# A change to a kernel

A Trainium2 kernel in Tile. Each change is traced through the code before it is run; then its result is given, and at the end why.

## The inputs

From the reference program:

~~~python
D_MODEL = 1024
BATCH = 1
SEQ = 512
DEPTH = 2
HEAD_DIM = 64
NA_HEADS = 8
DIFF_HEADS = 4
GQA_Q_HEADS = 8
GQA_KV_HEADS = 2
BRANCH_WIDTH = 512
N_BRANCHES = 3
D_FF = 2816
GRID_W = 64
NA_WIN_ROWS = 8
NA_WIN_COLS = 16
WINDOW = 128
BLOCK = 128
T5_BUCKETS = 32
T5_MAX_DIST = 128
T5_HEADS = DIFF_HEADS + GQA_Q_HEADS
NEG_INF = -1e30
EPS = 1e-6
PROJ_SPLITS = (
    NA_HEADS * HEAD_DIM, NA_HEADS * HEAD_DIM, NA_HEADS * HEAD_DIM,
    DIFF_HEADS * 2 * HEAD_DIM, DIFF_HEADS * 2 * HEAD_DIM, DIFF_HEADS * 2 * HEAD_DIM,
    GQA_Q_HEADS * HEAD_DIM, GQA_KV_HEADS * HEAD_DIM, GQA_KV_HEADS * HEAD_DIM,
)
W_IN_COLS = sum(PROJ_SPLITS)
PROJ_OFFSETS = tuple(sum(PROJ_SPLITS[:i + 1]) for i in range(len(PROJ_SPLITS) - 1))
kernel_name = "hybrid_parallel_gated_encoder"
_drawn_inputs = setup_inputs
def setup_inputs(seed: int = 0) -> dict:
    key = jax.random.key(seed)
    ks = jax.random.split(key, 16)
    def nrm(k, shape, scale):
        return jax.random.normal(k, shape, jnp.float32) * scale
    return {
        "x": nrm(ks[0], (BATCH, SEQ, D_MODEL), 1.0),
        "w_in": nrm(ks[1], (DEPTH, D_MODEL, W_IN_COLS), D_MODEL ** -0.5),
        "w_branch": nrm(ks[2], (DEPTH, N_BRANCHES, BRANCH_WIDTH, D_MODEL), BRANCH_WIDTH ** -0.5),
        "w_gate": nrm(ks[3], (DEPTH, D_MODEL, N_BRANCHES * D_MODEL), D_MODEL ** -0.5),
        "b_gate": nrm(ks[4], (DEPTH, N_BRANCHES * D_MODEL), 0.02),
        "w_o": nrm(ks[5], (DEPTH, D_MODEL, D_MODEL), D_MODEL ** -0.5),
        "norm_g": 1.0 + nrm(ks[6], (DEPTH, 3, D_MODEL), 0.02),
        "final_g": 1.0 + nrm(ks[7], (D_MODEL,), 0.02),
        "ffn_w_gate": nrm(ks[8], (DEPTH, 2, D_MODEL, D_FF), D_MODEL ** -0.5),
        "ffn_w_up": nrm(ks[9], (DEPTH, 2, D_MODEL, D_FF), D_MODEL ** -0.5),
        "ffn_w_down": nrm(ks[10], (DEPTH, 2, D_FF, D_MODEL), D_FF ** -0.5),
        "na_rpb": nrm(ks[11], (DEPTH, NA_HEADS, 2 * NA_WIN_ROWS - 1, 2 * NA_WIN_COLS - 1), 0.1),
        "diff_lambda": nrm(ks[12], (DEPTH, 4, HEAD_DIM), 0.1),
        "diff_subln_g": 1.0 + nrm(ks[13], (DEPTH, 2 * HEAD_DIM), 0.02),
        "gqa_sink": nrm(ks[14], (DEPTH, GQA_Q_HEADS), 0.5),
        "rel_bias_table": nrm(ks[15], (T5_BUCKETS, T5_HEADS), 0.1),
    }
def setup_inputs(seed=0):
    import zlib
    import numpy as np
    out = dict(_drawn_inputs(seed))
    spreads = {}
    factors = {'b_gate': 8.0,
     'final_g': 2.855,
     'na_rpb': 6.242,
     'diff_lambda': 2.699,
     'diff_subln_g': 4.578,
     'gqa_sink': 8.0}
    for name, (base, spread) in spreads.items():
        noise = np.random.default_rng([zlib.crc32(name.encode()), seed]).standard_normal(out[name].shape)
        drawn = base * np.exp(spread * noise) if base else spread * noise
        out[name] = __import__('jax').numpy.asarray(drawn.astype(out[name].dtype))
    for name, factor in factors.items():
        out[name] = (out[name] * factor).astype(out[name].dtype)
    return out
~~~

## The kernel

This version passes the check below. Parts that the changes do not touch are left out, as marked.

~~~python
import math
from contextlib import ExitStack
import numpy as np
import concourse.bass as bass
import concourse.tile as tile
from concourse import mybir
from concourse.masks import make_identity
from concourse._compat import with_exitstack
F32 = mybir.dt.float32
F32R = mybir.dt.float32r
AF = mybir.ActivationFunctionType
ALU = mybir.AluOpType
P = 128
S = 512
D = 1024
KC = D // P
DEPTH = 2
FF = 2816
MF = FF // P
GRID = 64
ROWS = S // GRID
H = S // 2
NEG = 1e30
BIG = 3e38
# ... lines 25 to 32 stand in the diff
    const = ctx.enter_context(tc.tile_pool(name="const", bufs=1))
    xpool = ctx.enter_context(tc.tile_pool(name="xpool", bufs=1))
    wpool = ctx.enter_context(tc.tile_pool(name="wpool", bufs=4))
    work = ctx.enter_context(tc.tile_pool(name="work", bufs=4))
    small = ctx.enter_context(tc.tile_pool(name="small", bufs=6))
    dram = ctx.enter_context(tc.tile_pool(name="dram", bufs=1, space=bass.MemoryType.DRAM))
    psum = ctx.enter_context(tc.tile_pool(name="psum", bufs=1, space=bass.MemoryType.PSUM))
# ... lines 40 to 47 stand in the diff
        residual[m] = dram.tile([P, S], F32, tag=f"d_x{step}_{m}", name="d_x")
        nc.gpsimd.dma_start(residual[m], t)
    ng = const.tile([P, DEPTH * 3 * KC], F32, tag="ng", name="ng")
    nc.scalar.dma_start(ng, a["norm_g"])
# ... lines 52 to 58 left out
    def weights(src, width=1024):
        raw = wpool.tile([P, 1024], F32, tag="raw", name="raw", bufs=3)
        hi = wpool.tile([P, 1024], F32R, tag="whi", name="whi")
        lo = wpool.tile([P, 1024], F32R, tag="wlo", name="wlo")
        for c in range(0, src.shape[-1], width):
            w = slice(c, min(c + width, src.shape[-1]))
            nc.sync.dma_start(raw[:, w], src[:, w])
            nc.scalar.copy(hi[:, w], raw[:, w])
            nc.vector.tensor_tensor(out=lo[:, w], in0=raw[:, w], in1=f(hi[:, w]), op=ALU.subtract)
        return hi, lo
    def parted(src, dst=None):
        hi = wpool.tile([P, 1024], F32R, tag="whi", name="whi")
        lo = wpool.tile([P, 1024], F32R, tag="wlo", name="wlo")
        nc.scalar.copy(hi, src)
        nc.vector.tensor_tensor(out=lo, in0=src, in1=f(hi), op=ALU.subtract)
        return hi, lo
    def mm_tile():
        return psum.tile([P, S], F32, tag="mm", name="mm", bufs=3)
    def st_tile():
        return psum.tile([P, S], F32, tag="t", name="st", bufs=2)
    def product(ps, wparts, xhi, xlo):
        n = len(wparts)
        for k, (wh, wl) in enumerate(wparts):
            nc.tensor.matmul(ps, wh, xhi[k], start=k == 0, stop=False)
            nc.tensor.matmul(ps, wh, xlo[k], start=False, stop=False)
        for k, (wh, wl) in enumerate(wparts):
            nc.tensor.matmul(ps, wl, xhi[k], start=False, stop=k == n - 1)
    def cols(w, n, width=P):
        return [(w[0][:, i * width : (i + 1) * width], w[1][:, i * width : (i + 1) * width]) for i in range(n)]
    def split(src, pool, tag, bufs=None):
        hi = pool.tile([P, S], F32R, tag=tag, name=tag, bufs=bufs)
        nc.scalar.copy(hi, src)
        lo = pool.tile([P, S], F32R, tag=tag, name=tag, bufs=bufs)
        nc.vector.tensor_tensor(out=lo, in0=src, in1=f(hi), op=ALU.subtract)
        return hi, lo
    class Norm:
# ... lines 95 to 100 left out
        def parts(self, k, xk):
            g = self.gain[:, k : k + 1]
            hi = xpool.tile([P, S], F32R, tag=f"h{k}", name=f"h{k}")
            nc.scalar.activation(hi, xk, AF.Copy, scale=g)
            lo = xpool.tile([P, S], F32R, tag=f"l{k}", name=f"l{k}")
# ... lines 106 to 115 left out
        def sums(self):
# ... lines 117 to 119 left out
        def finish(self):
            pb = spread(self.rs)
            rb = work.tile([P, S], F32, tag="rb", name="rb", bufs=1)
            nc.scalar.copy(rb, pb)
            self.rb = rb
    def rstd(sq, scale, rt, rs):
        ps = st_tile()
# ... lines 127 to 139 left out
    def reversed_view(t, last, dims):
        return bass.AP(tensor=t.tensor, offset=t.offset + last, ap=[list(t.ap[0]), *[[-s, n] for s, n in dims]])
    hot = []
    tab = small.tile([32, 36], F32, tag="tab", name="tab", bufs=1)
    def table_loads(fp):
        nc.gpsimd.memset(tab, 0.0)
        hot.extend(fp.tile([32, 512], F32, tag="g", name="hot", bufs=GBUFS) for _ in range(2))
# ... lines 147 to 150 left out
    def position_tables(fp):
        for i in range(2):
            ps = st_tile()
            nc.tensor.matmul(ps[0:36, :], tab, hot[i], start=True, stop=True)
            td = fp.tile([36, 512], F32, tag="g", name="td", bufs=GBUFS)
# ... lines 156 to 159 left out
                nc.gpsimd.dma_start(d_gqa[:, 0:256], td[0:8, 256:512])
            else:
                nc.vector.memset(td[0:8, 128:256], NEG)
                nc.gpsimd.dma_start(d_gqa[:, 256:512], td[0:8, 0:256])
    own = []
    mask = small.tile([P, 3, 32], F32, tag="mask", name="mask", bufs=1)
    small.tile([P, 48], F32, tag="pad", name="pad", bufs=1)
    def small_loads():
        nc.gpsimd.dma_start(mask, a["na_mask"])
        for l in range(DEPTH):
            bg = small.tile([P, 24], F32, tag=f"bg{l}", name="bg", bufs=1)
            nc.gpsimd.dma_start(bg, a["b_gate"][l])
            sg = small.tile([P, 1], F32, tag=f"sg{l}", name="sg", bufs=1)
            nc.gpsimd.dma_start(sg, a["subln_g"][l])
            sink = small.tile([P, 8], F32, tag=f"sink{l}", name="sink", bufs=1)
            nc.gpsimd.dma_start(sink, a["gqa_sink"][l : l + 1, :].to_broadcast([P, 8]))
            lq = work.tile([P, 2, 2, 64], F32, tag="x", name="lq", bufs=2)
            nc.gpsimd.dma_start(
                lq.rearrange("p a b d -> p (a b d)"), a["diff_lambda"][l : l + 1, :].to_broadcast([P, 256])
            )
            own.append([bg, sg, sink, lq])
    def small_values(fp):
        for l in range(DEPTH):
            bg, sg, sink, lq = own[l]
# ... lines 184 to 188 left out
            lp = fp.tile([P, 2, 64], F32, tag="g", name="lp", bufs=GBUFS)
            nc.vector.tensor_tensor(out=lp, in0=lq[:, :, 0, :], in1=lq[:, :, 1, :], op=ALU.mult)
# ... lines 191 to 193 left out
            nlam = small.tile([P, 1], F32, tag=f"nlam{l}", name="nlam", bufs=1)
            nc.vector.tensor_tensor(out=nlam, in0=ls[:, 1:2], in1=ls[:, 0:1], op=ALU.subtract)
            nc.vector.tensor_scalar_add(nlam, nlam, -lam_init)
            own[l] = bg, sg, sink, nsink, nlam
    def advance(m, ps, rb, fp, nxt):
        t = x_tile(m)
        room = quarters(fp)
        d, sq = [room[:, n : n + 2, :].rearrange("p a c -> p (a c)") for n in (0, 2)]
        nc.vector.scalar_tensor_tensor(out=d, in0=ps, scalar=0.5, in1=rb, op0=ALU.mult, op1=ALU.mult)
        nc.vector.tensor_tensor(out=t, in0=d, in1=t, op=ALU.add)
        x_keep(m, t, nxt.step)
        nxt.chunk(m, t, lambda: sq)
    def ffn(l, i, h, nxt=None):
        with tc.tile_pool(name="ffn", bufs=1) as fp:
# ... lines 208 to 214 stand in the diff
            for m in range(2 if first else 0, MF):
# ... lines 216 to 224 stand in the diff
                wu = weights(a["w_gu"][l, i, m, 1])
                pg = mm_tile()
                product(pg, cols(wg, KC), h.hi, h.lo)
                if m == 0:
                    h.sums()
                pu = mm_tile()
# ... lines 231 to 245 stand in the diff
                for c in range(0, MF, 8):
                    n = min(8, MF - c)
                    parts.append((c, n, cols(weights(a["w_down"][l, i, m, :, c * P : (c + n) * P]), n)))
                ps = mm_tile()
                for c, n, w in parts:
                    for k in range(n):
                        nc.tensor.matmul(ps, w[k][0], ghi[c + k], start=c + k == 0, stop=False)
                        nc.tensor.matmul(ps, w[k][0], glo[c + k], start=False, stop=False)
                    for k in range(n):
                        nc.tensor.matmul(ps, w[k][1], ghi[c + k], start=False, stop=c + k == MF - 1)
                advance(m, ps, h.rb, fp, nxt)
# ... lines 257 to 264 stand in the diff
        t = quarters(fp).rearrange("p a c -> p (a c)")
        gn, un = t[:, 0:S], t[:, S : 2 * S]
        nc.vector.tensor_tensor(out=gn, in0=pg, in1=h.rb, op=ALU.mult)
        nc.scalar.activation(gn, gn, AF.Silu)
        nc.vector.tensor_tensor(out=un, in0=pu, in1=gn, op=ALU.mult)
        keep(fp, un, ghi, glo)
    class Sides:
        def __init__(self, fp, h, p, xs):
            e, o = p, 4 + p
            t = []
            for k in (e, o):
                x = xs[k]
                if x is None:
                    x = x_tile(k)
# ... lines 279 to 317 stand in the diff
            wh, wl = w
            for k, (bh, bl) in enumerate(b):
                nc.tensor.matmul(ps, wh[k], bh, start=start and k == 0, stop=False, skip_group_check=True)
                nc.tensor.matmul(ps, wh[k], bl, start=False, stop=False, skip_group_check=True)
            for k, (bh, bl) in enumerate(b):
                nc.tensor.matmul(ps, wl[k], bh, start=False, stop=stop and k == 3, skip_group_check=True)
        def side(n):
            return [s.t[n - 1] for s in sides]
        pa = mm_tile().rearrange("p (a c) -> p a c", a=2)
        pr = psum.tile([P, 2, H], F32, tag="s", name="pr", bufs=2)
        pv = psum.tile([P, 2, H], F32, tag="t", name="pv", bufs=2)
# ... lines 329 to 351 stand in the diff
            (wpool.tile([P, 1024], F32R, tag="whi", name="whi"), wpool.tile([P, 1024], F32R, tag="wlo", name="wlo"))
            for _ in range(4)
        ]
        ps = [mm_tile(), mm_tile(), mm_tile(), psum.tile([P, S], F32, tag="av", name="av", bufs=1)]
        xs = [None] * KC
        raws = [wpool.tile([P, 1024], F32, tag="raw", name="raw", bufs=3) for _ in range(3)]
        raws.append(fp.tile([P, 1024], F32, tag="sum", name="raw4", bufs=2))
        def load(k, queue):
            xs[k] = fp.tile([P, S], F32, tag="g", name="xf", bufs=GBUFS)
            queue.dma_start(xs[k], a["xT"][k])
        def fetch(n, w, queue):
            queue.dma_start(raws[n][:, w], a["w_gu"][l, i, n // 2, n % 2][:, w])
        def part(n, w):
            (hi, lo), raw = ws[n], raws[n]
            nc.scalar.copy(hi[:, w], raw[:, w])
            nc.vector.tensor_tensor(out=lo[:, w], in0=raw[:, w], in1=f(hi[:, w]), op=ALU.subtract)
        pairs = [slice(k * P, (k + 2) * P) for k in range(0, KC, 2)]
        for j, w in enumerate(pairs):
# ... lines 370 to 376 left out
        for k in range(KC):
            h.parts(k, xs[k])
            if k % 2 == 0:
                for n in range(4):
                    part(n, pairs[k // 2])
            for n in range(4):
                wk = slice(k * P, (k + 1) * P)
                nc.tensor.matmul(ps[n], ws[n][0][:, wk], h.hi[k], start=k == 0, stop=False)
                nc.tensor.matmul(ps[n], ws[n][0][:, wk], h.lo[k], start=False, stop=False)
        table_loads(fp)
        small_loads()
        for k in range(KC):
            h.square(k, xs[k], lambda: fp.tile([P, S], F32, tag="g", name="sq", bufs=GBUFS))
        for n in range(4):
            for k in range(KC):
                wk = slice(k * P, (k + 1) * P)
                nc.tensor.matmul(ps[n], ws[n][1][:, wk], h.hi[k], start=False, stop=k == KC - 1)
            if n == 1:
                h.sums()
            if n == 2:
                h.finish()
        gated(h, fp, ps[0], ps[1], ghi, glo)
# ... lines 399 to 407 stand in the diff
        pt = psum.tile([P, 4, P], F32, tag="t", name="t", bufs=2)
        for j in range(4):
# ... lines 410 to 416 stand in the diff
        ss = small.tile([P, 8], F32, tag="ss", name="ss", bufs=1)
        rs = small.tile([P, 8], F32, tag="rsf", name="rs", bufs=1)
        hr = rs[:, 4:8]
        nc.vector.tensor_scalar_mul(hr, h.rs[:, 0:4], 0.5)
        def rows(t, e):
            return at(out, 16 * t * D + e, [[D, 16], [GRID * D, ROWS], [1, half]])
        def chunk(c, e):
            return cols(weights(a["w_last"][e, c]), 2, half)
        def add(ps, w, c, t):
            ts = slice(t * P, (t + 1) * P)
            for k, (wh, wl) in enumerate(w):
                g, n = 2 * c + k, MF - 1
                nc.tensor.matmul(ps, ghi[g][:, ts], wh, start=g == 0, stop=False)
                nc.tensor.matmul(ps, glo[g][:, ts], wh, start=False, stop=False)
                nc.tensor.matmul(ps, ghi[g][:, ts], wl, start=False, stop=g == n)
        def advanced(ps, t, e):
            x = xt[t][e]
            nc.vector.scalar_tensor_tensor(out=x, in0=ps, scalar=hr[:, t : t + 1], in1=x, op0=ALU.mult, op1=ALU.add)
# ... lines 435 to 437 left out
        n = MF // 2
        ps = [psum.tile([P, half], F32, tag=g, name=g, bufs=b) for g, b in (("mm", 3), ("mm", 3), ("mm", 3), ("av", 1))]
        for c in range(n):
# ... lines 441 to 446 stand in the diff
            nc.vector.tensor_scalar(pre[:, t : t + 1], ss[:, 2 * t : 2 * t + 1], 1.0 / D, EPS, op0=ALU.mult, op1=ALU.add)
            nc.vector.tensor_tensor(out=x, in0=x, in1=fg[:, :half], op=ALU.mult)
        ps = [psum.tile([P, half], F32, tag=g, name=g, bufs=b) for g, b in (("s", 2), ("s", 2), ("t", 2), ("t", 2))]
        for c in range(n - 4):
            w = chunk(c, 1)
            for t in range(4):
                add(ps[t], w, c, t)
        ws = [chunk(c, 1) for c in range(n - 4, n)]
        for t in range(4):
            for c, w in enumerate(ws):
                add(ps[t], w, n - 4 + c, t)
            x = advanced(ps[t], t, 1)
            r = rs[:, t : t + 1]
            nc.vector.tensor_scalar(r, ss[:, 2 * t + 1 : 2 * t + 2], 1.0 / D, pre[:, t : t + 1], op0=ALU.mult, op1=ALU.add)
            nc.gpsimd.tensor_tensor(out=r, in0=r, in1=nhalf[:, 0:1], op=ALU.pow)
            x0 = xt[t][0]
            nc.scalar.activation(x0, x0, AF.Copy, scale=r)
            nc.sync.dma_start(rows(t, 0), x0)
            nc.vector.scalar_tensor_tensor(out=x, in0=x, scalar=r, in1=fg[:, half:], op0=ALU.mult, op1=ALU.mult)
            nc.scalar.dma_start(rows(t, half), x)
    def mixer(l, h, nxt):
        with tc.tile_pool(name="mix", bufs=1) as mp:
            bg, sg, sink, nsink, nlam = own[l]
# ... lines 470 to 496 left out
            def qk(n):
# ... lines 498 to 505 left out
                yield
                k = scaled_by(pk, 1.0) if n == 0 else project(2 * n + 1, 1.0)
                ks = [stack(k, odd) for odd in range(2)]
                pairs[n] = qs, [(t, t) for t in ks]
                yield
            def v_half(src, emit):
                wa, wb = weights(src[0]), weights(src[1])
                w = cols(wa, 4, 256) + cols(wb, 4, 256)
                for t in range(4):
                    ts = slice(t * P, (t + 1) * P)
                    ps = mm_tile()[:, :256]
                    for k in range(KC):
                        nc.tensor.matmul(ps, h.hi[k][:, ts], w[k][0], start=k == 0, stop=False)
                        nc.tensor.matmul(ps, h.lo[k][:, ts], w[k][0], start=False, stop=False)
                    for k in range(KC):
                        nc.tensor.matmul(ps, h.hi[k][:, ts], w[k][1], start=False, stop=k == KC - 1)
                    emit(t, ps, h.rs[:, t : t + 1])
                    if t % 2:
# ... lines 524 to 540 stand in the diff
                        pv = ps[t][:, half * 256 : half * 256 + 256].rearrange("p (h d) -> p h d", d=64)
                        nc.scalar.activation(v[:, :, 0:64], pv, AF.Copy, scale=r)
                        nc.vector.scalar_tensor_tensor(
                            out=v[:, :, 64:P], in0=pv, scalar=r, in1=f(v[:, :, 0:64]), op0=ALU.mult, op1=ALU.subtract
                        )
                        v_na[half].append(v)
                yield
            def v_diff(half):
                blocks = []
                v_d.append(blocks)
                def emit(t, ps, r):
                    v = mp.tile([P, 2, 256], F32R, tag="v", name="vd", bufs=8)
                    nc.scalar.activation(v[:, 0, :], ps, AF.Copy, scale=r)
                    nc.vector.scalar_tensor_tensor(
                        out=v[:, 1, :], in0=ps, scalar=r, in1=f(v[:, 0, :]), op0=ALU.mult, op1=ALU.subtract
                    )
                    blocks.append(v)
                yield from v_half(a["w_v"][l, half], emit)
# ... lines 559 to 563 left out
            def l_tile():
                return mp.tile([P, S], F32, tag="lg", name="lg", bufs=5)
# ... lines 566 to 605 left out
            def attend_na(pair):
# ... lines 607 to 609 left out
                for odd in range(2):
                    head = 2 * pair + odd
                    rp = work.tile([P, 640], F32, tag="acc", name="rp", bufs=1)
                    src = a["na_rpb"]
# ... lines 614 to 621 left out
                    bias = mp.tile([P, 3, 32, ROWS], F32, tag="pb", name="nab", bufs=2)
# ... lines 623 to 630 left out
                    tot = small.tile([P, 4], F32, tag="tot", name="tot")
# ... lines 632 to 640 left out
                    for j in range(4):
# ... lines 642 to 648 left out
                        softmax(
                            p,
                            ps,
                            bias[:, (0, 1, 1, 2)[j]].rearrange("p c r -> p (c r)"),
                            BIG,
                            negm[:, j : j + 1],
                            tot[:, j : j + 1],
                        )
                        nc.vector.reciprocal(tot[:, j : j + 1], tot[:, j : j + 1])
                        nc.scalar.activation(p, p, AF.Copy, scale=tot[:, j : j + 1])
                        yield after(2, lambda j=j, p=full, turned=turned: turned(j, p))
            def attend_diff(head):
                q, k = pairs.pop(4 + head)
                v = v_d[head // 2]
# ... lines 663 to 669 stand in the diff
                    for b in range(4):
                        nc.tensor.transpose(pt[:, b, :], p[:, b * P : (b + 1) * P], ident)
                    nc.scalar.copy(ph[:, :, jj, :], pt)
                    nc.vector.tensor_tensor(out=pl[:, :, jj, :], in0=pt, in1=f(ph[:, :, jj, :]), op=ALU.subtract)
                    if jj:
                        return lambda: gather(half, ph, pl)
                def gather(half, ph, pl):
                    if half == 0:
                        held.append(av_tile())
# ... lines 679 to 681 left out
                    for b in range(4):
                        e = slice((head % 2) * P, (head % 2) * P + P)
                        hi = ph[:, b].rearrange("p a c -> p (a c)")
                        lo = pl[:, b].rearrange("p a c -> p (a c)")
                        for vp, pp in ((v[b][:, 0, e], hi), (v[b][:, 0, e], lo), (v[b][:, 1, e], hi)):
# ... lines 687 to 702 left out
                for half in range(2):
                    ph = mp.tile([P, 4, 2, P], F32R, tag="pt", name="ph", bufs=4)
                    pl = mp.tile([P, 4, 2, P], F32R, tag="pt", name="pl", bufs=4)
                    for jj in range(2):
                        j = 2 * half + jj
                        negm = small.tile([P, 4], F32, tag="negm", name="negm")
                        tot = small.tile([P, 4], F32, tag="tot", name="tot")
                        pc = []
                        for c in range(2):
                            ps = s_tile()
                            scores(ps, q[c], k[c], slice(j * P, j * P + P), slice(0, S))
                            pc.append(l_tile())
                            softmax(
                                pc[c],
                                ps,
                                bias[:, 48 - 16 * j : 112 - 16 * j].rearrange("p c r -> p (c r)"),
                                BIG,
                                negm[:, c : c + 1],
                                tot[:, c : c + 1],
                            )
# ... lines 723 to 729 stand in the diff
                        )
                        yield lambda half=half, jj=jj, p=pc[0], ph=ph, pl=pl: turn(half, jj, p, ph, pl)
            def attend_gqa(pair):
                q, kd, v = q_gqa[pair], kv_gqa[0], kv_gqa[1]
                y = mp.tile([P, S], F32, tag="y", name="y", bufs=2)
                g = pair // 2
                for odd in range(2):
                    head = 2 * pair + odd
                    bias = mp.tile([P, 384], F32, tag="pb", name="cb", bufs=2)
                    nc.sync.dma_start(bias, at(d_gqa, head * 512, [[1, P], [1, 384]]))
                    negm = small.tile([P, 4], F32, tag="negm", name="negm")
                    tot = small.tile([P, 4], F32, tag="tot", name="tot")
                    ph = mp.tile([P, 10, P], F32R, tag="pt", name="ph", bufs=4)
                    pl = mp.tile([P, 10, P], F32R, tag="pt", name="pl", bufs=4)
                    def folded(odd=odd, ph=ph, pl=pl):
                        fold(
                            y,
                            gather([b[:, g] for b in v], ph, pl),
                            odd,
                            lambda ap: ap.rearrange("p (c r) -> p r c", r=ROWS),
                            lambda ap: ap.rearrange("p (r c) -> p r c", c=GRID),
                        )
                        if odd:
                            ys[2].append(split(y, mp, "yp", 12))
                    def turned(j, p, ph=ph, pl=pl, folded=folded):
                        turn(j, p, ph, pl)
                        return folded if j == 3 else None
                    for j in range(4):
                        i0, i1 = near(j)
                        w = (i1 - i0 + 1) * P
                        u = (i0 - j + 1) * P
                        ps = s_tile()[:, :w]
                        scores(ps, (q[odd], q[odd]), kd[g], slice(j * P, j * P + P), slice(i0 * P, i0 * P + w))
                        p = l_tile()[:, :w]
                        softmax(p, ps, reversed_view(bias, 383 - u, [[1, w]]), nsink[:, head : head + 1], negm[:, j : j + 1], tot[:, j : j + 1])
                        se = small.tile([P, 1], F32, tag="se", name="se")
                        nc.scalar.activation(se, negm[:, j : j + 1], AF.Exp, bias=sink[:, head : head + 1])
                        nc.vector.tensor_tensor(out=tot[:, j : j + 1], in0=tot[:, j : j + 1], in1=se, op=ALU.add)
                        nc.vector.reciprocal(tot[:, j : j + 1], tot[:, j : j + 1])
                        nc.scalar.activation(p, p, AF.Copy, scale=tot[:, j : j + 1])
                        yield after(2, lambda j=j, p=p, turned=turned: turned(j, p))
            def gate(i, m, tag="gate", bufs=3):
                w = weights(a["w_gate"][l, i, m])
                ps = mm_tile()
                product(ps, cols(w, KC), h.hi, h.lo)
                z = mp.tile([P, S], F32, tag="qn", name="z", bufs=2)
                nc.vector.tensor_tensor(out=z, in0=ps, in1=h.rb, op=ALU.mult)
                t = mp.tile([P, S], F32, tag=tag, name="gate", bufs=bufs)
                nc.scalar.activation(t, z, AF.Tanh, bias=bg[:, i * KC + m : i * KC + m + 1], scale=0.5)
                gates[i, m] = t
                yield
# ... lines 781 to 790 stand in the diff
                    if i > 0:
                        nc.vector.tensor_tensor(out=merged[m], in0=merged[m], in1=t, op=ALU.add)
                    if i == 2:
                        mh[m] = mp.tile([P, S], F32R, tag="qk", name="mh", bufs=12)
                        nc.scalar.copy(mh[m], merged[m])
                        ml[m] = mp.tile([P, S], F32R, tag="v", name="ml", bufs=8)
                        nc.vector.tensor_tensor(out=ml[m], in0=merged[m], in1=f(mh[m]), op=ALU.subtract)
                yield
            def gqa_keys():
                kq = project(20, 1.0, True)
                kd = []
                for g in range(2):
                    t = stack(kq, g)
# ... lines 804 to 809 stand in the diff
                vc = []
                for t in range(4):
                    v = mp.tile([P, 2, P], F32R, tag="v", name="vc", bufs=8)
                    pv = vt[:, t, :].rearrange("p (g d) -> p g d", d=64)
                    nc.scalar.copy(v[:, :, 0:64], pv)
                    nc.vector.tensor_tensor(out=v[:, :, 64:P], in0=pv, in1=f(v[:, :, 0:64]), op=ALU.subtract)
                    vc.append(v)
                kv_gqa.extend((kd, vc))
                yield
            def gqa_queries(pair):
                q = project(16 + pair, -0.125, True)
                q_gqa.append([stack(q, odd) for odd in range(2)])
                yield
            merged = [mp.tile([P, S], F32, tag=f"m{m}", name=f"m{m}") for m in range(KC)]
            mh, ml = [None] * KC, [None] * KC
# ... lines 825 to 840 left out
            def beside(attention, steps, n):
                flat = (x for g in steps for x in g)
                done = 0
                for i in range(8):
                    while done * 8 < n * (i + 1):
                        next(flat, None)
                        done += 1
                    step(next(attention))
                run([flat])
            def g0(*ms):
                return [gate(0, m) for m in ms]
            def g1(*ms):
                return [gate(1, m) for m in ms]
            run([qk(0), v_stacked()])
            beside(attend_na(0), [qk(1), *g0(0)], 3)
            beside(attend_na(1), [qk(2), *g0(1)], 3)
            beside(attend_na(2), [qk(3), *g0(2)], 3)
            beside(attend_na(3), [qk(4), v_diff(0)], 4)
# ... lines 859 to 866 stand in the diff
            last = [gate(2, 6), gate(2, 7)]
            while later:
                step(None)
                run([last.pop(0)] if last else [])
            run([merge(2, m) for m in range(4)])
            for m in range(KC):
# ... lines 873 to 879 stand in the diff
    def gain(l, i):
        return ng[:, (l * 3 + i) * KC : (l * 3 + i + 1) * KC]
    h = Norm(0, gain(0, 0))
# ... lines 883 to 892 left out
def _one_hot():
    rel = 511 - np.arange(1024)
    n = np.abs(rel)
    bucket = np.where(n < 8, n, 7 + np.sum(n[:, None] >= np.array(T5_STEPS), axis=1)) + 16 * (rel > 0)
# ... lines 897 to 917 left out
    o["w_gu"] = np.stack([_tiles(i["ffn_w_gate"], KC, MF), _tiles(i["ffn_w_up"], KC, MF)], axis=3)
# ... lines 919 to 964 left out
~~~

## The check

Each version is built for the chip and then run in the instruction-level simulator with its race detector on. The run must end, and the outputs must be finite and agree with the reference within bounds. A version can fail by a data race, a semaphore race, a deadlock, NaN or inf, wrong values, a read of memory that it has not written, or a refusal by the build. The simulator fills memory that was never written with NaN and refuses most reads of bytes that still belong to an earlier tile. Tile gives a tile its slot at its first write; tiles of one tag take their slots in the order in which the code first writes them, while other ready work may be reordered; a deadlock over slots is found when the kernel is built. The race detector takes semaphore waits and drains, with what follows from them, as order. Queue order serves between TensorE's matmuls and transposes, except in the row-tile case below; on another engine it does not order a compute instruction's write after an earlier compute instruction's read, whatever the distance. It also counts as data races, when nothing orders them, two engines on one PSUM bank and 32-partition quadrant, reads included; two matmuls from different row tiles of one tiling mode into one bank and quadrant; and two Pool instructions in which different Q7 cores both read or both write the same 16 partitions, the cores being counted from each operand's start partition. A wait on an engine's compute instruction covers its earlier compute instructions. Most reads of SBUF or PSUM bytes last written under another tensor's name are refused, padding included.

## Change 1, to the kernel above

~~~diff
--- before.py
+++ after.py
@@ -25,8 +25,8 @@
 EPS = 1e-6
 NA_WIN = (0, 64, 192, 256)
 T5_STEPS = (8, 12, 16, 23, 32, 46, 64, 91)
-SEVEN = (3, 4, 6, 7, 9, 10, 12, 13, 15, 16, 18, 19)
-GBUFS = 2 * (SEVEN[-1] + 1)
+PLAIN = 3
+GBUFS = 2 * MF
 @with_exitstack
 def encoder(ctx: ExitStack, tc: tile.TileContext, a: dict, out: bass.AP):
     nc = tc.nc
@@ -40,8 +40,9 @@
     def f(ap):
         return ap.bitcast(F32)
     residual = [a["xT"][k] for k in range(KC)]
-    def x_tile(m):
-        t = work.tile([P, S], F32, tag="x", name="x", bufs=2)
+    def x_tile(m, t=None):
+        if t is None:
+            t = work.tile([P, S], F32, tag="x", name="x", bufs=2)
         nc.gpsimd.dma_start(t, residual[m])
         return t
     def x_keep(m, t, step):
@@ -208,7 +209,6 @@
             ghi, glo = [], []
             first = l == 0 and i == 0
             xs = [None] * KC
-            xt = None
             if first:
                 xs = opening(l, i, h, fp, ghi, glo)
             sides = []
@@ -216,9 +216,10 @@
                 if m == 6 and first:
                     position_tables(fp)
                     small_values(fp)
-                if m in (SEVEN[1:] if first else SEVEN):
-                    if not sides:
-                        sides = [Sides(fp, h, p, xs) for p in range(4)]
+                if m >= PLAIN + first:
+                    if m == PLAIN + first:
+                        for s in sides:
+                            s.last()
                     seven(l, i, m, h, fp, sides, ghi, glo)
                     continue
                 wg = weights(a["w_gu"][l, i, m, 0])
@@ -231,15 +232,11 @@
                 product(pu, cols(wu, KC), h.hi, h.lo)
                 if m == 0:
                     h.finish()
-                if nxt is None and m >= MF - 2:
-                    xt = xt or x_room(fp)
-                    for k in range(4):
-                        x_turned(xt, 4 * (m - MF + 2) + k)
                 gated(h, fp, pg, pu, ghi, glo)
-                if m == (2 if first else 1):
+                if m == PLAIN + first - 2:
                     sides = [Sides(fp, h, p, xs) for p in range(4)]
             if nxt is None:
-                finish(fp, ghi, glo, xt, h)
+                finish(fp, ghi, glo, h)
                 return
             for m in range(KC):
                 parts = []
@@ -257,8 +254,7 @@
     def quarters(fp):
         return fp.tile([P, 5, H], F32, tag="gu", name="gu", bufs=2)
     def keep(fp, un, ghi, glo):
-        late = len(ghi) > SEVEN[-1]
-        hi, lo = split(un, fp, "side" if late else "g", 16 if late else GBUFS)
+        hi, lo = split(un, fp, "g", GBUFS)
         ghi.append(hi)
         glo.append(lo)
     def gated(h, fp, pg, pu, ghi, glo):
@@ -279,39 +275,45 @@
                 nc.scalar.activation(x, x, AF.Copy, scale=h.gain[:, k : k + 1])
                 t.append(x)
             b11, b12, b21, b22 = t[0][:, :H], t[0][:, H:], t[1][:, :H], t[1][:, H:]
-            raw = fp.tile([P, 4, H], F32, tag="sum", name="tsum", bufs=2)
-            t1, t2, t3, t4 = [raw[:, n, :] for n in range(4)]
-            nc.vector.tensor_tensor(out=t1, in0=b12, in1=b11, op=ALU.subtract)
-            nc.vector.tensor_tensor(out=t2, in0=b22, in1=t1, op=ALU.subtract)
+            one, two = [fp.tile([P, 2, H], F32, tag="g", name="tsum", bufs=GBUFS) for _ in range(2)]
+            t1, t2, t3, t4 = one[:, 0], one[:, 1], two[:, 0], two[:, 1]
+            nc.vector.tensor_tensor(out=t1, in0=b11, in1=b12, op=ALU.subtract)
+            nc.vector.scalar_tensor_tensor(out=t2, in0=t1, scalar=-1.0, in1=b22, op0=ALU.mult, op1=ALU.subtract)
             nc.vector.tensor_tensor(out=t3, in0=b22, in1=b12, op=ALU.subtract)
-            nc.vector.tensor_tensor(out=t4, in0=b21, in1=t2, op=ALU.subtract)
-            both = [split(raw[:, n : n + 2, :].rearrange("p a c -> p (a c)"), fp, "side", 16) for n in (0, 2)]
-            self.t = [(both[n // 2][0][:, n % 2 * H :][:, :H], both[n // 2][1][:, n % 2 * H :][:, :H]) for n in range(4)]
+            nc.vector.scalar_tensor_tensor(out=t4, in0=t2, scalar=-1.0, in1=b21, op0=ALU.mult, op1=ALU.subtract)
+            hi, lo = split(one.rearrange("p a c -> p (a c)"), fp, "side", 12)
+            both = fp.tile([P, S], F32R, tag="side", name="side", bufs=12)
+            self.halves(t3, both[:, :H], both[:, H:])
+            self.t = [(hi[:, :H], lo[:, :H]), (hi[:, H:], lo[:, H:]), (both[:, :H], both[:, H:])]
             self.b11 = h.hi[e][:, :H], h.lo[e][:, :H]
             self.b21 = h.hi[o][:, :H], h.lo[o][:, :H]
             self.b22 = h.hi[o][:, H:], h.lo[o][:, H:]
+            self.t4, self.b12 = t4, (h.hi[e][:, H:], h.lo[e][:, H:])
+        def halves(self, src, hi, lo):
+            nc.scalar.copy(hi, src)
+            nc.vector.tensor_tensor(out=lo, in0=src, in1=f(hi), op=ALU.subtract)
+        def last(self):
+            self.halves(self.t4, *self.b12)
+            self.t.append(self.b12)
     def seven(l, i, m, h, fp, sides, ghi, glo):
-        def raw(n):
-            t = wpool.tile([P, 1024], F32, tag="raw", name="raw", bufs=3)
-            nc.sync.dma_start(t, a["w_gu"][l, i, m, n])
-            return t, t[:, 0:S], t[:, S:]
-        ra, a11, a12 = raw(0)
-        wa = parted(ra)
-        rb, a21, a22 = raw(1)
+        gu = a["w_gu"][l, i, m]
+        sums = fp.tile([P, 2, S], F32, tag="sum", name="wsum", bufs=2)
+        nc.sync.dma_start(sums, gu.rearrange("n p c -> p n c")[:, :, 0:S])
+        sums = sums.rearrange("p n c -> p (n c)")
+        nc.gpsimd.dma_start(sums, gu[1], accum_op=ALU.add)
+        raw = wpool.tile([P, 1024], F32, tag="raw", name="raw", bufs=3)
+        nc.sync.dma_start(raw, gu[0])
+        a22 = work.tile([P, S], F32, tag="x", name="a22", bufs=2)
+        nc.sync.dma_start(a22, gu[1, :, S:])
+        wa = parted(raw)
         w22 = [fp.tile([P, S], F32R, tag=g, name=g) for g in ("w22h", "w22l")]
         nc.scalar.copy(w22[0], a22)
         nc.vector.tensor_tensor(out=w22[1], in0=a22, in1=f(w22[0]), op=ALU.subtract)
-        def two():
-            t = fp.tile([P, 1024], F32, tag="sum", name="wsum", bufs=2)
-            return t, t[:, 0:S], t[:, S:]
-        r1, s1, s3 = two()
-        nc.vector.tensor_tensor(out=s1, in0=a21, in1=a22, op=ALU.add)
-        nc.vector.tensor_tensor(out=s3, in0=a11, in1=a21, op=ALU.subtract)
-        w13 = parted(r1)
-        r2, s2, s4 = two()
-        nc.vector.tensor_tensor(out=s2, in0=s1, in1=a11, op=ALU.subtract)
-        nc.vector.tensor_tensor(out=s4, in0=a12, in1=s2, op=ALU.subtract)
-        w24 = parted(r2)
+        w31 = parted(sums)
+        s2, s4 = raw[:, :S], raw[:, S:]
+        nc.vector.tensor_tensor(out=s2, in0=sums[:, S:], in1=s2, op=ALU.add)
+        nc.vector.tensor_tensor(out=s4, in0=s2, in1=s4, op=ALU.add)
+        w24 = parted(raw)
         def blocks(w, at=0):
             return [[t[:, at + k * P : at + k * P + P] for k in range(4)] for t in w]
         def block_product(ps, w, b, start=False, stop=False):
@@ -329,23 +331,23 @@
         gu = quarters(fp)
         c11, c21, u2, u3 = gu[:, 0], gu[:, 3:5], gu[:, 4], gu[:, 2]
         block_product(pa[:, 0], blocks(wa), [s.b11 for s in sides], start=True)
-        block_product(pr[:, 0], blocks(w13), side(1), start=True)
         nc.scalar.copy(u2, pa[:, 0])
+        block_product(pr[:, 0], blocks(w31, S), side(1), start=True)
+        block_product(pa[:, 0], blocks(wa, S), [s.b21 for s in sides])
+        nc.scalar.copy(c11, pa[:, 0])
+        block_product(pr[:, 1], blocks(w31), side(3))
         block_product(pv[:, 0], blocks(w22), side(4), start=True, stop=True)
         nc.scalar.copy(pv[:, 1], pr[:, 0])
-        block_product(pa[:, 0], blocks(wa, S), [s.b21 for s in sides])
         block_product(pa[:, 1], blocks(w24), side(2), stop=True)
         nc.vector.tensor_tensor(out=u2, in0=pa[:, 1], in1=u2, op=ALU.add)
-        nc.scalar.copy(c11, pa[:, 0])
-        block_product(pr[:, 0], blocks(w24, S), [s.b22 for s in sides])
-        block_product(pr[:, 1], blocks(w13, S), side(3), stop=True)
+        block_product(pr[:, 0], blocks(w24, S), [s.b22 for s in sides], stop=True)
         nc.vector.tensor_tensor(out=gu[:, 1:3], in0=pr, in1=u2.unsqueeze(1).to_broadcast([P, 2, H]), op=ALU.add)
         nc.vector.tensor_tensor(out=c21, in0=pv, in1=u3.unsqueeze(1).to_broadcast([P, 2, H]), op=ALU.add)
         gn = gu[:, 0:2].rearrange("p a c -> p (a c)")
         un = c21.rearrange("p a c -> p (a c)")
         nc.vector.tensor_tensor(out=gn, in0=gn, in1=h.rb, op=ALU.mult)
         nc.scalar.activation(gn, gn, AF.Silu)
-        nc.vector.tensor_tensor(out=un, in0=un, in1=gn, op=ALU.mult)
+        nc.vector.scalar_tensor_tensor(out=un, in0=un, scalar=-1.0, in1=gn, op0=ALU.mult, op1=ALU.mult)
         keep(fp, un, ghi, glo)
     def opening(l, i, h, fp, ghi, glo):
         ws = [
@@ -399,9 +401,7 @@
         gated(h, fp, ps[2], ps[3], ghi, glo)
         return xs
     def x_room(fp):
-        side = [fp.tile([P, S], F32, tag="side", name="xt", bufs=16) for _ in range(6)]
-        t = fp.tile([P, 2, S], F32, tag="sum", name="xt", bufs=2)
-        side += [t[:, 0], t[:, 1]]
+        side = [fp.tile([P, S], F32, tag="side", name="xt", bufs=12) for _ in range(8)]
         return [side[2 * t : 2 * t + 2] for t in range(4)]
     def x_turned(xt, k):
         t = x_tile(k)
@@ -410,7 +410,7 @@
             nc.tensor.transpose(pt[:, j, :], t[:, j * P : (j + 1) * P], ident)
         for j in range(4):
             nc.scalar.copy(xt[j][k // 4][:, k % 4 * P : (k % 4 + 1) * P], pt[:, j])
-    def finish(fp, ghi, glo, xt, h):
+    def finish(fp, ghi, glo, h):
         half = D // 2
         fg = fp.tile([P, D], F32, tag="sum", name="fg", bufs=2)
         nc.scalar.dma_start(fg, a["final_g"].to_broadcast([P, D]))
@@ -441,6 +441,10 @@
             w = chunk(c, 0)
             for t in range(4):
                 add(ps[t], w, c, t)
+            if c == 0:
+                xt = x_room(fp)
+            elif c <= KC:
+                x_turned(xt, c - 1)
         pre = small.tile([P, 4], F32, tag="pre", name="pre", bufs=1)
         for t in range(4):
             x = advanced(ps[t], t, 0)
@@ -524,17 +528,28 @@
                         yield
             def v_stacked():
                 ps = [mm_tile(), mm_tile(), mm_tile(), av_tile()]
-                for c in range(4):
+                def high(t, k, wh):
+                    ts = slice(t * P, (t + 1) * P)
+                    nc.tensor.matmul(ps[t], h.hi[k][:, ts], wh, start=k == 0, stop=False)
+                    nc.tensor.matmul(ps[t], h.lo[k][:, ts], wh, start=False, stop=False)
+                def low(t, k, wl):
+                    nc.tensor.matmul(ps[t], h.hi[k][:, t * P : (t + 1) * P], wl, start=False, stop=k == KC - 1)
+                for c in range(3):
                     w = cols(weights(a["w_va"][l, c]), 2, S)
-                    for k, (wh, wl) in enumerate(w, 2 * c):
+                    for k, (wh, _) in enumerate(w, 2 * c):
                         for t in range(4):
-                            ts = slice(t * P, (t + 1) * P)
-                            nc.tensor.matmul(ps[t], h.hi[k][:, ts], wh, start=k == 0, stop=False)
-                            nc.tensor.matmul(ps[t], h.lo[k][:, ts], wh, start=False, stop=False)
-                            nc.tensor.matmul(ps[t], h.hi[k][:, ts], wl, start=False, stop=k == KC - 1)
+                            high(t, k, wh)
+                    for k, (_, wl) in enumerate(w, 2 * c):
+                        for t in range(4):
+                            low(t, k, wl)
                     yield
+                w = cols(weights(a["w_va"][l, 3]), 2, S)
                 v_na.extend(([], []))
                 for t in range(4):
+                    for k, (wh, _) in enumerate(w, 6):
+                        high(t, k, wh)
+                    for k, (_, wl) in enumerate(w, 6):
+                        low(t, k, wl)
                     r = h.rs[:, t : t + 1]
                     for half in range(2):
                         v = mp.tile([P, 4, P], F32R, tag="v", name="vn", bufs=8)
@@ -663,7 +678,8 @@
                 db = work.tile([P, 640], F32, tag="acc", name="db", bufs=1)
                 nc.sync.dma_start(db[:, 0:560], at(d_diff, head * 1024, [[1, 16], [64, 8], [1, 560]]))
                 bias = mp.tile([P, 112, ROWS], F32, tag="pb", name="dpb", bufs=2)
-                nc.gpsimd.tensor_copy(out=bias, in_=reversed_view(db, 559, [[1, 112], [GRID, ROWS]]))
+                for c in range(0, 112, 28):
+                    nc.gpsimd.tensor_copy(out=bias[:, c : c + 28], in_=reversed_view(db, 559 - c, [[1, 28], [GRID, ROWS]]))
                 held = []
                 def turn(half, jj, p, ph, pl):
                     pt = t_tile()
@@ -723,7 +739,7 @@
                             if c == 0:
                                 yield None
                         nc.vector.reciprocal(tot[:, 0:2], tot[:, 0:2])
-                        nc.vector.tensor_tensor(out=tot[:, 1:2], in0=tot[:, 1:2], in1=nlam, op=ALU.mult)
+                        nc.scalar.activation(tot[:, 1:2], tot[:, 1:2], AF.Copy, scale=nlam)
                         nc.scalar.activation(pc[1], pc[1], AF.Copy, scale=tot[:, 1:2])
                         nc.vector.scalar_tensor_tensor(
                             out=pc[0], in0=pc[0], scalar=tot[:, 0:1], in1=pc[1], op0=ALU.mult, op1=ALU.add
@@ -781,10 +797,15 @@
             def merge(i, mm):
                 yh, yl = [t[0] for t in ys[i]], [t[1] for t in ys[i]]
                 w = cols(weights(a["w_branch"][l, i, mm]), 8)
-                for odd in range(2):
+                both = [mm_tile(), mm_tile()]
+                for k in range(4):
+                    for ps, (wh, _) in zip(both, (w[k], w[4 + k])):
+                        nc.tensor.matmul(ps, wh, yh[k], start=k == 0, stop=False)
+                        nc.tensor.matmul(ps, wh, yl[k], start=False, stop=False)
+                for odd, ps in enumerate(both):
                     m = 2 * mm + odd
-                    ps = mm_tile()
-                    product(ps, w[4 * odd : 4 * odd + 4], yh, yl)
+                    for k in range(4):
+                        nc.tensor.matmul(ps, w[4 * odd + k][1], yh[k], start=False, stop=k == 3)
                     t = gates.pop((i, m))
                     o = merged[m] if i == 0 else t
                     nc.vector.scalar_tensor_tensor(out=o, in0=t, scalar=1.0, in1=ps, op0=ALU.add, op1=ALU.mult)
@@ -804,6 +825,7 @@
                     kd.append((t, swapped(t)))
                 yield
                 vf = project(21, 1.0, True)
+                yield
                 vt = t_tile()
                 for t in range(4):
                     nc.tensor.transpose(vt[:, t, :], vf[:, t * P : (t + 1) * P], ident)
@@ -859,8 +881,8 @@
             beside(attend_diff(0), [qk(5), (None,), (None,), merge(0, 0), *g0(3, 4), merge(0, 1)], 8)
             beside(attend_diff(1), [g0(5)[0], merge(0, 2), qk(6), v_diff(1)], 6)
             beside(attend_diff(2), [*g0(6, 7), qk(7)], 4)
-            beside(attend_diff(3), [merge(0, 3), gqa_keys(), gqa_queries(0), *g1(0, 1)], 6)
-            beside(attend_gqa(0), [*g1(2), *[gqa_queries(p) for p in (1, 2, 3)], merge(1, 0), *g1(3)], 6)
+            beside(attend_diff(3), [merge(0, 3), gqa_keys(), gqa_queries(0), *g1(0, 1)], 7)
+            beside(attend_gqa(0), [*g1(2), *[gqa_queries(p) for p in (1, 2, 3)], merge(1, 0), *g1(3)], 5)
             beside(attend_gqa(1), [*g1(4), merge(1, 1), *g1(5, 6), merge(1, 2), *g1(7)], 6)
             beside(attend_gqa(2), [merge(1, 3), *[gate(2, m, "v", 8) for m in range(3)]], 4)
             beside(attend_gqa(3), [gate(2, 3, "v", 8), *[gate(2, m) for m in (4, 5)]], 3)
@@ -873,7 +895,7 @@
                 w = weights(a["w_o"][l, m])
                 ps = mm_tile()
                 product(ps, cols(w, KC), mh, ml)
-                t = x_tile(m)
+                t = x_tile(m, l_tile())
                 nc.vector.scalar_tensor_tensor(out=t, in0=ps, scalar=0.5, in1=t, op0=ALU.mult, op1=ALU.add)
                 x_keep(m, t, nxt.step)
                 nxt.chunk(m, t, lambda: mp.tile([P, S], F32, tag="sq", name="sq", bufs=2))
~~~

### Trace

1. The diff, in order.
- Constants: `PLAIN = 3`, `GBUFS = 2 * MF` = 44 (was 40).
- `x_tile(m, t=None)`: the destination tile may be passed in.
- `ffn`: m below `PLAIN + first` runs plainly, the rest through `seven`; `s.last()` runs once; `xt` moves to `finish`.
- `keep`: every pair goes to tag "g".
- `Sides`: temporaries move to tag "g", signs change, "side" drops to 12, and `last` writes over half of `h.hi[e]` and `h.lo[e]`.
- `seven`: an accumulating DMA, `a22` in `work` tag "x", new signs, a new matmul order in pa/pr/pv.
- `x_room`, `finish`: eight "side" tiles, with turning inside the c loop.
- `v_stacked`, `merge`: matmuls regrouped.
- `attend_diff`: the bias copy is cut in four; the nlam product moves to ScalarE.
- `gqa_keys`: one more yield, with new `beside` counts.
- `mixer` tail: x goes in an `l_tile()`.

2. Space in the ffn pool. Before: g 40 × 2 KiB + side 16 × 2 KiB = 112 KiB. After: 44 × 2 + 12 × 2 = 112 KiB. "sum" stays at two 4 KiB tiles. No growth.

3. Signs in `seven`. Does the un-negated host `w_gu` still give the right product? `sums` first holds (a11, a21). `accum_op=ALU.add` with `gu[1]` = (a21, a22) makes it (a11+a21, a21+a22). Take the up rows as negated: S3 = a11+a21, and −S1 = a21+a22. `t1 = b11 - b12` is −T1, so P5 = S1·T1 holds. `s2` = (a21+a22)+a11 is −S2; `t2` = −t1 − b22 = −T2, so P6 holds. `s4` = s2 + a12 = a12 − S2. `t4` = −t2 − b21 = T2 − b21, times a22, equals (−a22)(b21 − T2), as C21 needs. The result is (gate, −up), and `scalar=-1.0` in the last `scalar_tensor_tensor` restores up. Right.

4. PSUM bits in `seven`. pr is 2 × 256 fp32, one 2 KiB bank. `pr[:, 0]` starts and clears the whole bank, as the Trainium skill's PSUM page states for a first matmul. `pr[:, 1]` without start finds clear bits and overwrites; `pr[:, 0]` then accumulates s4·b22 after `nc.scalar.copy(pv[:, 1], pr[:, 0])` has taken P5. pa does the same: u2 is copied after P1, c11 after P1+P2. Engine changes on one bank follow tile dependencies, which Tile serializes. Closed.

5. `last()` writes t4's parts over `h.hi[e][:, H:]`. Who reads that half later? Plain matmuls are finished at m = 2 (or 3 when first); `seven` takes e only through b11 = `[:, :H]`. `side(4)` reads s.t[3], appended by `last` before the first `seven`. The overwrite waits for the earlier matmul reads by tile tracking. Closed.

6. Accumulating DMA. Skill: DMA page, accumulate is SWDGE only, and needs the earlier write's completion. It is issued from `nc.gpsimd`, source and destination are both fp32, and it writes the same tile as the sync DMA before it, so Tile puts a wait between them. `sums` is rebound to a view of the same tile. Closed.

7. Slots of tag "x" in `work`, bufs=2. Users: `x_tile`, `lq`, and now `a22`. Trace the first ffn (l = 0, i = 0). `opening` calls `small_loads`, which for l = 0 and 1 allocates `lq = work.tile([P, 2, 2, 64], ..., tag="x", name="lq", bufs=2)` and writes each by DMA. Two tiles, two slots: both are taken. Their visible reader is `small_values`: `nc.vector.tensor_tensor(out=lp, in0=lq[:, :, 0, :], in1=lq[:, :, 1, :], ...)`, called at `if m == 6 and first`. Neither slot can be released before those reads.

8. Which "x" writes come between? `Sides` at m = 2 takes `xs[k]` from `opening`, not None, so it takes no x slot. With first, `m >= PLAIN + first` is m >= 4. So m = 4 and m = 5 call `seven` before m = 6. There `a22 = work.tile([P, S], F32, tag="x", name="a22", bufs=2)` is written by `nc.sync.dma_start(a22, gu[1, :, S:])`. At m = 4 this is the third "x" tile; it needs lq of l = 0 released. The old `seven` at m = 4 took its a22 from "raw", so this collision is new.

9. Can the read of lq be moved ahead of m = 4? The scheduler may reorder ready work, and lq itself depends only on its DMA. But lp is `fp.tile([P, 2, 64], F32, tag="g", name="lp", bufs=GBUFS)`. Tiles of one tag are first written in code order. Ahead of lp in "g" stand the hi/lo tiles from `keep` of m = 4 and m = 5, as well as td. `keep` at m = 4 splits `un`, which comes from c21 = pv + u3, and pv[:, 0] is `block_product(pv[:, 0], blocks(w22), side(4), ...)`, with w22 made from a22.

10. The cycle is: DMA into a22 (m = 4) waits for the lq slot; the slot waits for the lp multiply; lp's first write waits behind hi of m = 4 in tag "g"; hi of m = 4 waits for pv[:, 0]; that waits for w22, hence for a22. Could a free "g" slot break it? By m = 4 the written g tiles are xf 8, hot 2, sq 7, keep 4 + 2 + 2 and tsum 8 = 33 of 44, so slots are free; the order within the tag is what binds, not the count. Nothing printed ends lq earlier: lines 184–193 are partly left out, but they sit in the same `small_values`, and the multiply that reads lq is printed.

11. Remaining places. `finish`: x_room takes 8 of 12 "side" slots after the last `seven`; x_turned k = 0..7 runs at c = 1..8 of n = 11, before `advanced`; transposes go to tag "t", apart from mm and av. The pieces at c = 84 reach down to 559 − 84 − 27 − 448 = 0, inside db, and cover 4 × 28 = 112 columns. `merge`: two mm tiles, two separate banks, one start each. `v_stacked`: four banks, each with one start at k = 0 and a stop at k = 7. ScalarE scaling by nlam uses a [P,1] operand, which is legal. No further fault is seen there.

12. Forecast: algebra, PSUM flags and space hold. The one certain fault is the wait loop over tag "x" between lq and a22 at m = 4 of the first ffn, on every schedule that keeps tag order. It needs no data and no timing, so the build should find it before anything else. The remaining doubt is whether lp could be written out of tag order.

Verdict before the run: it deadlocks (chance of passing: 8 in 100).

### Result

The version deadlocked.

~~~text
DeadlockException: Deadlock detected!
Tile a22_596 (needed by I-597, InstDMACopy from kernel.py::307) is waiting for a slot of tag 'x' of pool 'work' (bufs=2); all of that tag's slots are held by lq_286, lq_294.
Tile raw_1262 (needed by I-1263, InstDMACopy from kernel.py::305) is waiting for a slot of tag 'raw' (without tag= or offset=, a tile's tag is its name) of pool 'wpool' (bufs=3); all of that tag's slots are held by raw_1010, raw_1136, raw_884.
Tile pr_907 (needed by I-923, InstMatmult from kernel.py::322) is waiting for a slot of tag 's' of pool 'psum' (bufs=2); all of that tag's slots are held by pr_617, pr_743.
Tile gu_909 (needed by I-922, InstTensorCopy from kernel.py::334) is waiting for a slot of tag 'gu' (without tag= or offset=, a tile's tag is its name) of pool 'ffn' (bufs=2); all of that tag's slots are held by gu_619, gu_745.
Tile whi_902 (needed by I-904, InstTensorCopy from kernel.py::73) is waiting for a slot of tag 'whi' (without tag= or offset=, a tile's tag is its name) of pool 'wpool' (bufs=4); all of that tag's slots are held by whi_612, whi_738, whi_888, whi_896.
Tile wsum_1259 (needed by I-1260, InstDMACopy from kernel.py::301) is waiting for a slot of tag 'sum' of pool 'ffn' (bufs=2); all of that tag's slots are held by wsum_1007, wsum_1133.
If the tiles on a line above must be live at the same time, raise bufs= for their tag or give some of them another tag.
  line 983, in kernel: with _tile.TileContext(nc) as tc:
~~~

## Trying a fix

Steps 7 to 10 found it: `a22_596` at m = 4 wants tag "x" with bufs=2 held by `lq_286` and `lq_294`, whose reader waits for m = 6. The other lines show later tiles queued behind that wait. Reading lq before the first `seven` frees both slots.

~~~diff
--- before.py
+++ after.py
@@ -214,5 +214,5 @@
             sides = []
             for m in range(2 if first else 0, MF):
-                if m == 6 and first:
+                if first and m == PLAIN + first:
                     position_tables(fp)
                     small_values(fp)
~~~

At m = 4 both lq reads now precede `a22`, and each lp precedes `keep` of m = 4 in tag "g". The first writes there reach 33 plus two td and two lp, 37 of 44, so no slot is awaited. Space and tags are unchanged. The remaining risk is a fault that the deadlock hid, in the accumulating DMA, the left-out lines or the new mixer order. Chance of passing: 80 in 100.

The patched version passed the check.

The run confirms that the cycle is gone and that no second fault lay behind it for the check; the patched version was not run on a chip. The patch cures the fault. It moves `position_tables` as well as `small_values` from m = 6 to m = 4, so their work no longer follows two `seven` calls. The count of 37 rests on left-out lines: the body of `square`, which is taken to write seven `sq` tiles, and parts of `position_tables` and `small_values`. Another tag for `lq` in `small_loads` would also take `lq` out of the cycle; whether SBUF has room for a new tag is not shown.

## Why change 1 failed

The deciding rule is that tiles of one tag are first written in code order, as the check states. A free slot in tag "g" therefore could not let `lp` go ahead of the tiles that `keep` writes at m = 4. Before the change `lq` also held both "x" slots until `small_values`, but `a22` was a slice of a "raw" tile, and no other printed line asked for an "x" slot in between.

On a chip. The build stops while the instructions are being ordered, so no program exists and nothing reaches a chip.

The trace in hindsight. Steps 7 to 10 hold and decided it. Recounted: 44 + 12 slots equal the old 40 + 16, so 112 KiB; 559 − 84 − 27 − 448 = 0; MF // 2 = 11. The 33 written "g" tiles add up, but `sq` 7 rests on the left-out body of `square`. Step 10 also leaned on unprinted lines in `small_values`, and said so. The patched version passed with the rest of the change in place, which settles for the check the doubts on signs, PSUM starts, the accumulating DMA and `last`.

To carry over. When a change moves a tile to another tag, list that tag's live holders at the new tile's first write, and if they fill its slots, check that no last read which must free one waits on the new tile, whether through data, through another slot or, as here, through code order within some other tag.
